# A change to a kernel

A Trainium2 kernel in raw Bass. Each change is traced through the code before it is run; then its result is given, and at the end why.

## The inputs

From the reference program:

~~~python
D_MODEL = 1024
BATCH = 1
SEQ = 256
DEPTH = 2
MOBA_HEADS = 8
HEAD_DIM = D_MODEL // MOBA_HEADS
ROT_DIM = HEAD_DIM // 4
ROPE_THETA = 500000.0
MOBA_BLOCK = 256
MOBA_TOPK = 3
MOBA_Q_CHUNK = 32
DSA_HEADS = 8
DSA_KV_HEADS = 2
DSA_TOPK_MAX = 256
DSA_Q_CHUNK = 128
IDX_HEADS = 8
IDX_DIM = 64
IDX_ROT_DIM = IDX_DIM // 4
D_FF = -(-8 * D_MODEL // (3 * 256)) * 256
MOBA_W = MOBA_HEADS * HEAD_DIM
DSA_QW = DSA_HEADS * HEAD_DIM
DSA_KVW = DSA_KV_HEADS * HEAD_DIM
IDX_QW = IDX_HEADS * IDX_DIM
IN_SIZES = (MOBA_W, MOBA_W, MOBA_W, DSA_QW, DSA_KVW, DSA_KVW, IDX_QW, IDX_DIM, IDX_HEADS, D_MODEL, D_MODEL)
N_IN = 3 * MOBA_W + DSA_QW + 2 * DSA_KVW + IDX_QW + IDX_DIM + IDX_HEADS + 2 * D_MODEL
N_MOD = 6
NORM_EPS = 1e-6
NEG_INF = -1e30
kernel_name = "hybrid_moba_dsa_gated_block"
_drawn_inputs = setup_inputs
def setup_inputs(seed: int = 0) -> dict:
    key = jax.random.key(seed)
    ks = jax.random.split(key, 16)
    f32 = jnp.float32
    x = jax.random.normal(ks[0], (BATCH, SEQ, D_MODEL), f32)
    c = jax.random.normal(ks[1], (BATCH, D_MODEL), f32)
    offset = jax.random.randint(ks[2], (BATCH, 1), 0, 4096, dtype=jnp.int32)
    positions = (offset + jnp.arange(SEQ, dtype=jnp.int32)[None, :]).astype(jnp.int32)
    def nrm(k, shape, fan_in):
        return jax.random.normal(k, shape, f32) * (fan_in ** -0.5)
    def gain(k):
        return 1.0 + 0.05 * jax.random.normal(k, (DEPTH, D_MODEL), f32)
    return {
        "x": x,
        "c": c,
        "positions": positions,
        "w_ada": nrm(ks[3], (DEPTH, D_MODEL, N_MOD * D_MODEL), D_MODEL),
        "b_ada": 0.01 * jax.random.normal(ks[4], (DEPTH, N_MOD * D_MODEL), f32),
        "g_pre_mix": gain(ks[5]),
        "g_post_mix": gain(ks[6]),
        "w_in": nrm(ks[7], (DEPTH, D_MODEL, N_IN), D_MODEL),
        "w_out": nrm(ks[8], (DEPTH, D_MODEL, D_MODEL), D_MODEL),
        "g_pre_ffn": gain(ks[9]),
        "g_post_ffn": gain(ks[10]),
        "w_gate": nrm(ks[11], (DEPTH, D_MODEL, D_FF), D_MODEL),
        "w_up": nrm(ks[12], (DEPTH, D_MODEL, D_FF), D_MODEL),
        "w_down": nrm(ks[13], (DEPTH, D_FF, D_MODEL), D_FF),
    }
def setup_inputs(seed=0):
    import zlib
    import numpy as np
    out = dict(_drawn_inputs(seed))
    spreads = {}
    factors = {}
    for name, (base, spread) in spreads.items():
        noise = np.random.default_rng([zlib.crc32(name.encode()), seed]).standard_normal(out[name].shape)
        drawn = base * np.exp(spread * noise) if base else spread * noise
        out[name] = __import__('jax').numpy.asarray(drawn.astype(out[name].dtype))
    for name, factor in factors.items():
        out[name] = (out[name] * factor).astype(out[name].dtype)
    return out
~~~

## The kernel

This version passes the check below. Parts that the changes do not touch are left out, as marked.

~~~python
from contextlib import ExitStack
import numpy as np
import concourse.bass as bass
from concourse import mybir
P = 128
D = 1024
SEQ = 256
DEPTH = 2
TT = SEQ // P
KT = D // P
DH = 128
HALF = DH // 4 // 2
IH, IDH = 8, 64
IHALF = IDH // 4 // 2
FF = 2816
N_TOP = SEQ // 4
THETA = 500000.0
EPS = 1e-6
# ... lines 19 to 26 left out
N_CHUNK = 15
# ... lines 28 to 30 left out
N_FF = FF // 256
# ... lines 32 to 34 left out
RAW, RING = 3, 5
# ... lines 36 to 50 left out
def down_unit(j):
    return FFN_UNIT + (3 * j + 4 if j < N_FF - 1 else 3 * j + 2)
# ... lines 53 to 78 left out
    return (1, 1, 1, 1, 1, 1, 1, 1, 0, 0, 0), (9,)
def up_splits(j):
# ... lines 81 to 91 stand in the diff
ATTENDED = [(dsa, h + b) for dsa, h in HEAD_CHUNKS for b in range(1 + dsa)]
HEADS = len(ATTENDED)
def hybrid_decoder_trunk(nc, x_in, c_in, pos_in, const_in, w_ada, b_ada, gains, w_stream, out):
    with ExitStack() as ctx:
        def sb(name, shape, dt=F32):
            return ctx.enter_context(nc.sbuf_tensor(name, shape, dt))
        def sem(name):
            return ctx.enter_context(nc.semaphore(name))
        ps = ctx.enter_context(nc.psum_tensor("ps", [P, 8, 512], F32))
        QKT, SCO, PTB, OUT = 4, 5, 6, 7
# ... lines 102 to 108 left out
        mixed = sb("mixed", [P, TT, D])
        scale_t = sb("scale_t", [P, D])
        shift_t = sb("shift_t", [P, D])
        gate_t = sb("gate_t", [P, D])
        acc = sb("acc", [P, D])
# ... lines 114 to 120 stand in the diff
        region = sb("region", [P, 4 * SEQ])
        qiT = region[:, :].rearrange("p (b n) -> p b n", b=4)
# ... lines 123 to 130 left out
        ffn_s = relu[:, :, 0:256]
        score = sb("score", [P, 3 * P])
        keep = sb("keep", [P, 3 * P])
        ffn_m = sb("ffn_m", [P, TT, 256])
        m_hi = sb("m_hi", [P, 2, 2, SEQ], F32R)
        m_lo = sb("m_lo", [P, 2, 2, SEQ], F32R)
# ... lines 137 to 149 left out
        icos_t = sb("icos_t", [P, TT, 2 * IHALF])
        isin_t = sb("isin_t", [P, TT, 2 * IHALF])
        wis = sb("wis", [P, TT, IH])
        gtmp = kiT[:, :].rearrange("p (t n) -> p t n", t=TT)
        max8 = sb("max8", [P, 2, 8])
        ssq = sb("ssq", [P, TT])
        rstd = sb("rstd", [P, TT])
        rms = sb("rms", [P, TT, 2])
        nmax = sb("nmax", [P, 2, TT])
        rsum = sb("rsum", [P, 2, TT])
        rinv = sb("rinv", [P, TT])
# ... lines 161 to 163 left out
        s_raw = [sem(f"raw_landed{i}") for i in range(RAW)]
# ... lines 165 to 172 left out
        s_shift = sem("shift_table")
# ... lines 174 to 177 left out
        s_rstd = sem("rstd_ready")
        s_own_rstd = sem("own_rstd_ready")
# ... lines 180 to 182 left out
        s_pj = sem("pj_copied")
# ... lines 184 to 189 left out
        s_sq = sem("squares_summed")
        s_silu = sem("silu_done")
# ... lines 192 to 198 left out
        s_xup = sem("x_updated")
        s_final = sem("half_result_ready")
        s_m = sem("m_ready")
# ... lines 202 to 207 stand in the diff
        s_used = sem("unit_used")
        s_iT = sem("index_turned")
        s_qT = sem("qk_turned")
        s_logit = sem("index_logits")
# ... lines 212 to 214 left out
        s_turn = sem("act_turned")
        s_y = sem("sublayer_out")
        s_up = sem("up_projected")
        s_adasum = sem("modulation_summed")
        s_fed = sem("shift_piece_used")
        N_MM, N_ROPE, N_QT, N_TURN, N_SPLIT = 2 * N_CHUNK, N_CHUNK, N_CHUNK - 2, 12 + 2 * N_FF, 12 + 2 * N_FF
# ... lines 221 to 223 left out
        def piece_at(n):
            if n < ADA_RING:
                return start_at[n], s_ada[n], 16
# ... lines 227 to 233 stand in the diff
        def is_head(c):
            return FIRST_HEAD <= c < N_CHUNK
# ... lines 236 to 241 left out
            return vhead(c, 1 if is_pair(c) else 0)
        used_units = ([chunk_units(c)[0] for c in range(N_CHUNK) if c != 1] + [OUT_UNIT + i for i in range(KT // 2 - 1)]
                      + sorted([up_unit(j) for j in range(N_FF)] + [down_unit(j) for j in range(N_FF - 1)]))
        N_USED = len(used_units)
        def inverse_rms(engine, link, t, done):
            u, y, e = rms[:, t, 0:1], rstd[:, t:t + 1], rms[:, t, 1:2]
# ... lines 248 to 255 stand in the diff
        def wait_rstd(eng, n):
            if n in OWN_NORMS:
                eng.wait_ge(s_own_rstd, OWN_NORMS.index(n) + 1)
            else:
                eng.wait_ge(s_rstd, POOL_NORMS.index(n) + 1)
        def wait_multiplied(eng, U):
            l, u = U // UNITS, U % UNITS
# ... lines 263 to 269 stand in the diff
                eng.wait_ge(s_y, 4 * l + 4)
            else:
                j = [up_unit(j) + 1 for j in range(N_FF)].index(u)
                eng.wait_ge(s_up, 2 * (l * N_FF + j) + 2)
        block = ctx.enter_context(nc.Block())
        @block.sync
        def _(sp):
            pieces = [0]
            def load_unit(l, u):
# ... lines 279 to 281 left out
                if U >= RAW:
                    sp.wait_ge(s_lo, U - RAW + 1)
                n = unit_cols(U % UNITS)
                sp.dma_start(raw[:, U % RAW, 0:n], w_stream[U // UNITS, U % UNITS, :, 0:n]).then_inc(s_raw[U % RAW], 16)
            def load_pieces(count):
                for _ in range(count):
                    n = START_ORDER[pieces[0]] if pieces[0] < START else pieces[0]
                    l, part = MADE[n // KT]
                    dst, landed, _ = piece_at(n)
# ... lines 291 to 336 left out
        def _(pool):
            links = [0]
            def link(ins):
                ins.then_inc(s_pool, 1)
                links[0] += 1
                pool.wait_ge(s_pool, links[0])
# ... lines 343 to 352 left out
            def finish(n, i, l, which):
                reduce(n, i)
                pool.dma_start(tables[i][:, :], gains[which, l:l + 1, :].broadcast_to([P, D])).then_inc(s_gain, 16)
            def finish_shift(n, done):
                reduce(n, 2)
                nc.gpsimd.tensor_copy(shift_t[:, :], acc[:, :]).then_inc(s_shift, 1)
                pool.wait_ge(s_shift, done)
            def wait_norm_used(n):
                l, mid, of, t = NORMS[n]
                if of == "y":
                    pool.wait_ge(s_xup, 4 * l + (0 if mid else 2) + t + 1)
                else:
                    pool.wait_ge(s_h, 8 * l + (4 if mid else 8) + 2 * t + 2)
            def norm(n):
                if n in OWN_NORMS:
                    return
                t = NORMS[n][3]
                pool.wait_ge(s_sq, n + 1)
                if n > 1:
                    wait_norm_used(last_norm(n))
                inverse_rms(nc.gpsimd, link, t, s_rstd)
            seed(acc, 0, SC1, s_bias0[0])
            seed(gate_t, 0, SH1, s_bias0[1])
            pool.dma_start(scale_t[:, :], gains[0, 0:1, :].broadcast_to([P, D])).then_inc(s_gain0, 16)
            pool.wait_ge(s_const, 32)
            link(nc.gpsimd.tensor_copy(posf[:, :], pos[:, :]))
# ... lines 379 to 407 left out
            for l in range(DEPTH):
# ... lines 409 to 422 left out
                more = l + 1 < DEPTH
                pool.wait_ge(s_xup, 4 * l + 2)
# ... lines 425 to 430 left out
                if more:
                    pool.wait_ge(s_table, 2 + 4 * l + 3)
# ... lines 433 to 440 stand in the diff
                U = l * UNITS + u
                if U >= DEPTH * UNITS:
                    return
                n = unit_cols(U % UNITS)
                act.wait_ge(s_raw[U % RAW], 16 * (U // RAW + 1))
                if U >= RING:
# ... lines 447 to 456 stand in the diff
                    return
                dst = pj[:, c % 3, t, :]
                if c == 1:
                    nc.scalar.activation(dst[:, HALF_QI:2 * HALF_QI], src[:, 0:HALF_QI], ACT.Copy).then_inc(s_pj, 1)
# ... lines 461 to 478 left out
            def softmax_exp(l, v):
# ... lines 480 to 485 left out
                nc.scalar.activation(prob[:, 0:P], sx[:, 0:P], ACT.Exp, bias=nmax[:, v % 2, 0:1], scale=-1.0,
                                     accum_out=rsum[:, v % 2, 0:1])
# ... lines 488 to 520 left out
            def h_hi(l, kind, t):
                for i in range(2):
                    act_hi(l, kind, 2 * t + i, t_hi[:, 4 * i:4 * i + 4, t * P:(t + 1) * P],
                           ps[:, PTB + i, :].rearrange("p (k n) -> p k n", k=4))
            def mix_hi(l, i):
                act_hi(l, "mix", i, m_hi[:, i % 2, :, :], ps[:, QKT, :].rearrange("p (k n) -> p k n", k=2))
            def m_hi_split(l, j, t):
                if j > 1:
                    wait_multiplied(act, l * UNITS + down_unit(j - 2))
                act_hi(l, "m", 2 * j + t, m_hi[:, j % 2, :, t * P:(t + 1) * P],
                       ps[:, PTB + t, 0:256].rearrange("p (k n) -> p k n", k=2))
            def sum_squares(n):
                l, mid, of, t = NORMS[n]
                count = 4 * l + (0 if mid else 2) + t + 1
                if of == "y":
                    act.wait_ge(s_y, count)
                elif l < 0:
                    act.wait_ge(s_x, 16)
                else:
                    act.wait_ge(s_xup, count)
                if n > 1:
                    wait_rstd(act, last_norm(n))
                if n:
                    act.wait_ge(s_sq, n)
                src = x[:, t, :] if of == "x" else ps[:, 2 * t:2 * t + 2, :].rearrange("p b n -> p (b n)")
# ... lines 546 to 575 stand in the diff
                    if s - 1 < N_CHUNK:
                        copy_chunk(l, s - 1, 1)
# ... lines 578 to 597 left out
                    if s >= N_CHUNK:
# ... lines 599 to 608 stand in the diff
                    if j == 1:
                        m_hi_split(l, 0, 1)
                    for t in range(TT):
# ... lines 612 to 628 stand in the diff
            def link(ins):
                ins.then_inc(s_dve, 1)
                links[0] += 1
                dve.wait_ge(s_dve, links[0])
            def split_lo(l, u):
                U = l * UNITS + u
                if U >= DEPTH * UNITS:
                    return
                n = unit_cols(U % UNITS)
                dve.wait_ge(s_hi, U + 1)
                nc.vector.tensor_tensor(w_lo[:, U % RING, 0:n], raw[:, U % RAW, 0:n],
                                        w_hi[:, U % RING, 0:n].bitcast(F32), ALU.subtract).then_inc(s_lo, 1)
            pieces = [0]
            def add_pieces(many):
                for _ in range(many):
# ... lines 644 to 649 left out
                    src, landed, count = piece_at(n)
# ... lines 651 to 656 left out
            def first_scale(half):
                cols = slice(512 * half, 512 * half + 512)
# ... lines 659 to 666 left out
            def rotate(src, dst, heads, width, cos, sin, done):
                half = width // 2
                a = rope_a[:, 0:TT * heads * width].rearrange("p (t h w) -> p t h w", t=TT, h=heads)
                b = rope_b[:, 0:TT * heads * width].rearrange("p (t h w) -> p t h w", t=TT, h=heads)
                for t in range(TT):
# ... lines 672 to 674 left out
                    ins = nc.vector.tensor_tensor(b[:, t], src[:, t], sn, ALU.mult)
                link(ins)
                for t in range(TT):
# ... lines 678 to 682 left out
                    ins = nc.vector.tensor_tensor(x2, a1[:, :, half:], b1[:, :, 0:half], ALU.add)
                ins.then_inc(s_roped, 1)
                dve.wait_ge(s_roped, done)
            def rope(l, c):
# ... lines 687 to 693 stand in the diff
                    link(nc.vector.tensor_copy(kid[:, :, 1, :], kiw[:, :, 0:IDH]))
                    src = kiw[:, :, 0:2 * IHALF].rearrange("p t (h w) -> p t h w", h=1)
                    dst = [(kid[:, t, :, 0:IHALF], kid[:, t, :, IHALF:2 * IHALF]) for t in range(TT)]
# ... lines 697 to 719 left out
            def gate_head(l, c, b):
# ... lines 721 to 729 left out
                for t in range(TT):
                    dst = gtmp[:, t, :] if merge else mixed[:, t, cols]
                    ins = nc.vector.scalar_tensor_tensor(out=dst, in0=ps[:, OUT, t * P:(t + 1) * P],
                                                         scalar=rinv[:, t:t + 1], in1=gates[:, t, :],
                                                         op0=ALU.mult, op1=ALU.mult)
                if merge:
                    link(ins)
                    ins = nc.vector.tensor_tensor(mixed[:, :, cols], mixed[:, :, cols], gtmp, ALU.add)
                ins.then_inc(s_gated, 1)
                dve.wait_ge(s_gated, l * HEADS + v + 1)
            def add_index(l, i):
                dve.wait_ge(s_relu, 4 * l + i + 1)
                for b in range(2):
                    for t, cols in enumerate((slice(0, P), slice(P, 3 * P))):
                        first = i == 0 and b == 0
                        ins = nc.vector.scalar_tensor_tensor(
# ... lines 746 to 761 left out
            def act_lo(l, kind, i, dst, src, hi):
                dve.wait_ge(s_act_hi, l * N_SPLIT + turn_no(kind, i))
                nc.vector.tensor_tensor(dst, src, hi.bitcast(F32), ALU.subtract).then_inc(s_act_lo, 1)
            def h_lo(l, kind, t):
                for i in range(2):
                    at = (slice(None), slice(4 * i, 4 * i + 4), slice(t * P, (t + 1) * P))
                    act_lo(l, kind, 2 * t + i, t_lo[at], ps[:, PTB + i, :].rearrange("p (k n) -> p k n", k=4), t_hi[at])
            def mix_lo(l, i):
                at = (slice(None), i % 2, slice(None), slice(None))
                act_lo(l, "mix", i, m_lo[at], ps[:, QKT, :].rearrange("p (k n) -> p k n", k=2), m_hi[at])
            def m_lo_split(l, j, t):
# ... lines 773 to 797 stand in the diff
            def added(l, mid, t):
                wait_rstd(dve, NORMS.index((l, mid, "y", t)))
                dve.wait_ge(s_dve, made[t])
# ... lines 801 to 831 stand in the diff
            for k in range(KT):
# ... lines 833 to 840 left out
            dve.wait_ge(s_table, 2)
            for t in range(TT):
                scaled(t)
            dve.wait_ge(s_fed, KT)
            normed(-1, False, 0)
            split_lo(0, 0)
            split_lo(0, 1)
            h_lo(0, "h1", 0)
# ... lines 849 to 857 stand in the diff
                        mask_scores(l, vhead(s - 2))
# ... lines 859 to 894 left out
                gate_head(l, c, 0)
# ... lines 896 to 903 stand in the diff
                        split_lo(l, u)
                    add_pieces(max(many - 2, 0))
                    if j == 1:
                        m_lo_split(l, 0, 1)
                    for t in range(TT):
# ... lines 909 to 919 stand in the diff
                    if j:
                        m_lo_split(l, j, 1)
                    split_lo(l, behind[1])
# ... lines 923 to 936 stand in the diff
                if c < 2:
                    if l:
# ... lines 939 to 948 stand in the diff
                        pe.wait_ge(s_act_lo, l * N_SPLIT + turn_no("h1", 2 * t + k // 4))
                    U = l * UNITS + units[k // per]
                    if t == 0 and k % per == 0:
                        pe.wait_ge(s_lo, U + 1)
                    a = (k % per) * cols
                    ins = product(ps[:, bank, 0:cols], t_hi[:, k, t * P:(t + 1) * P], t_lo[:, k, t * P:(t + 1) * P],
# ... lines 955 to 961 stand in the diff
                U = l * UNITS + u
                pe.wait_ge(s_lo, U + 1)
                for n in range(2):
                    for k in range(2):
                        a = k * D + n * 512
                        ins = product(ps[:, 2 * t + n, :], hi[:, k, t * P:(t + 1) * P], lo[:, k, t * P:(t + 1) * P],
                                      w_hi[:, U % RING, a:a + 512], w_lo[:, U % RING, a:a + 512],
                                      first and k == 0, last and k == 1)
                    if between and n == 0:
                        between()
                if last:
                    ins.then_inc(s_y, 1)
                elif t == 1:
                    ins.then_inc(s_used, 1)
            def turn(dst, blocks, signal):
                for i, blk in enumerate(blocks):
                    ins = nc.tensor.transpose(dst[:, i * P:(i + 1) * P], blk, ident)
                ins.then_inc(signal, 1)
            def turn_h(l, kind, t):
                for i in range(2):
# ... lines 982 to 988 stand in the diff
                for i, bank in enumerate((QKT, PTB)):
                    turn(ps[:, bank, :], [pj[:, 1, t, (2 * i + j) * P:(2 * i + j + 1) * P]
# ... lines 991 to 1000 left out
            def index_logits(l, i):
                pe.wait_ge(s_iqk, 3 * l + 3)
                if i:
                    pe.wait_ge(s_relu, 4 * l + i)
                for b, bank in enumerate((SCO, OUT)):
                    rows = slice(IDH * b, IDH * (b + 1))
                    for t in range(TT):
                        ins = nc.tensor.matmul(ps[:, bank, t * P:(2 * t + 1) * P],
                                               qiT[rows, i, t * P:(t + 1) * P], kiT[rows, 0:(t + 1) * P],
                                               start=True, stop=True)
                ins.then_inc(s_logit, 1)
# ... lines 1012 to 1049 left out
            def first_modulation():
                pe.wait_ge(s_wide, 1)
                for k in range(KT):
                    n = KT + k
                    src, landed, count = piece_at(n)
# ... lines 1055 to 1070 left out
            def turn_mixed(l, i):
                pe.wait_ge(s_gated, l * HEADS + 1 + max(v for v, (_, h) in enumerate(ATTENDED) if h // 2 == i))
                if i < 2:
                    pe.wait_ge(s_qkT, l * N_QT + N_QT - 1 + i)
                if i:
                    pe.wait_ge(s_act_lo, l * N_SPLIT + turn_no("mix", i - 1))
                turn(ps[:, QKT, :],
                     [mixed[:, t, (2 * i + k) * P:(2 * i + k + 1) * P] for k in range(2) for t in range(TT)], s_turn)
# ... lines 1079 to 1085 stand in the diff
                    pe.wait_ge(s_m, 2 * (l * N_FF + j - 1) + t + 1)
                for k in range(KT):
                    if j == 0 and k % 4 == 0:
                        pe.wait_ge(s_act_lo, l * N_SPLIT + turn_no("h2", 2 * t + k // 4))
                    U = l * UNITS + up_unit(j) + k // 4
                    if t == 0 and k % 4 == 0:
                        pe.wait_ge(s_lo, U + 1)
                    a = (k % 4) * 512
                    ins = product(ps[:, QKT + t, :], t_hi[:, k, t * P:(t + 1) * P], t_lo[:, k, t * P:(t + 1) * P],
                                  w_hi[:, U % RING, a:a + 512], w_lo[:, U % RING, a:a + 512], k == 0, k == KT - 1)
                    if t == 1 and k == 3:
                        ins.then_inc(s_used, 1)
                    if between and k == TURN_AT:
                        between()
                ins.then_inc(s_up, 1)
            def turn_m(l, j, t):
# ... lines 1102 to 1112 stand in the diff
                if l:
                    fill(SCO, t_hi[:, 0, 0:P], t_hi[:, 0:2, :], 2 * SEQ, FFN_FILL)
                turn_h(l, "h1", 0)
                if l:
                    fill(SCO, m_hi[:, 0, 0, 0:P], m_hi[:, 0, :, :], 2 * SEQ, TURN_FILL)
# ... lines 1118 to 1133 stand in the diff
                        weigh_values(l, s - 3, 1)
                    if is_head(s - 2):
# ... lines 1136 to 1162 left out
                turn_h(l, "h2", 0)
                fill(SCO, m_hi[:, 0, 0, 0:P], m_hi[:, 0, :, :], 2 * SEQ, TURN_FILL)
# ... lines 1165 to 1171 stand in the diff
                    up(l, j, 1)
# ... lines 1173 to 1183 stand in the diff
    f = lambda a: np.asarray(a)
    w_in, w_out, w_gate, w_up, w_down = map(f, (w_in, w_out, w_gate, w_up, w_down))
# ... lines 1186 to 1236 left out
~~~

## The check

Each version is built for the chip and then run in the instruction-level simulator with its race detector on. The run must end, and the outputs must be finite and agree with the reference within bounds. A version can fail by a data race, a semaphore race, a deadlock, NaN or inf, wrong values, a read of memory that it has not written, or a refusal by the build. The simulator fills memory that was never written with NaN and refuses most reads of bytes that still belong to an earlier tile.

## Change 1, to the kernel above

~~~diff
--- before.py
+++ after.py
@@ -81,11 +81,12 @@
     ahead = [OUT_UNIT + 2 + RING, OUT_UNIT + 3 + RING] if j == 0 else [down_unit(j - 2) + RING] if j > 1 else []
     return ahead, [up_unit(j) + RING, up_unit(j) + 1 + RING]
 START_FILL = (5, 5, 18, 11, 0, 8, 0, 4)
-MIXER_FILL, FFN_FILL, TURN_FILL = 16, 23, 4
+MIXER_FILL, FFN_FILL, TURN_FILL = 16, 4, 4
 TURN_AT = 7
 NORMS = [(-1, False, "x", t) for t in range(TT)] + [n for l in range(DEPTH) for n in (
     (l, mid, of, t) for mid in (True, False) for t in range(TT) for of in ("yx" if mid or l + 1 < DEPTH else "y"))]
-OWN_NORMS = [n for n, (l, _, of, t) in enumerate(NORMS) if l >= 0 and of == "x"]
+OWN_NORMS = [n for n, (l, mid, of, t) in enumerate(NORMS)
+             if l >= 0 and (of == "x" or not mid and (t == 0 or l + 1 == DEPTH))]
 POOL_NORMS = [n for n in range(len(NORMS)) if n not in OWN_NORMS]
 def last_norm(n):
     return max((m for m in range(n) if NORMS[m][3] == NORMS[n][3]), default=None)
@@ -114,7 +115,7 @@
         tables = (gate_t, scale_t, shift_t)
         pj = sb("pj", [P, 3, TT, 512])
         hbuf = pj[:, :, :, :].rearrange("p b t n -> p b (t n)")
-        junk = hbuf[:, 2, :]
+        junk = mixed[:, 0, :]
         kiw = sb("kiw", [P, TT, SMALL])
         kid = sb("kid", [P, TT, 2, IDH])
         kiT = sb("kiT", [P, SEQ])
@@ -202,6 +203,7 @@
         s_adause = sem("ada_used")
         s_table = sem("table_made")
         s_dve = sem("dve_chain")
+        s_scaled = sem("x_scaled_on_pool")
         s_ones = sem("ones_set")
         s_wide = sem("wide_c_made")
         s_mm = sem("projected")
@@ -227,7 +229,9 @@
             if n < START - ADA_RING:
                 return start_at[n], s_pro[n - ADA_RING], 16
             return ada[:, n % ADA_RING, :], s_ada[n % ADA_RING], 16 * (2 + (n - START + ADA_RING) // ADA_RING)
-        def mm_no(c, t):
+        def mm_no(l, c, t):
+            if l and c < 3:
+                return 3 * t + c + 1
             return 2 * t + c + 1 if c < 2 else 2 * c + t + 1
         def turn_no(kind, i):
             return {"h1": 0, "mix": 4, "h2": 8, "m": 12}[kind] + i + 1
@@ -248,8 +252,12 @@
             link(engine.tensor_scalar(u, ssq[:, t:t + 1], EPS, 0.5, ALU.add, ALU.mult))
             link(engine.tensor_scalar(y.bitcast(I32), u.bitcast(I32), -0.5, RSQRT_BITS, ALU.mult, ALU.add))
             for step in range(NEWTON):
-                link(engine.tensor_scalar(e, y, u, y, ALU.mult, ALU.mult))
-                ins = engine.tensor_scalar(y, e, 1.5, y, ALU.subtract, ALU.mult)
+                if engine is nc.vector:
+                    link(engine.scalar_tensor_tensor(out=e, in0=y, scalar=u, in1=y, op0=ALU.mult, op1=ALU.mult))
+                    ins = engine.scalar_tensor_tensor(out=y, in0=e, scalar=1.5, in1=y, op0=ALU.subtract, op1=ALU.mult)
+                else:
+                    link(engine.tensor_scalar(e, y, u, y, ALU.mult, ALU.mult))
+                    ins = engine.tensor_scalar(y, e, 1.5, y, ALU.subtract, ALU.mult)
                 if step < NEWTON - 1:
                     link(ins)
             ins.then_inc(done, 1)
@@ -263,7 +271,7 @@
             if u in used_units:
                 eng.wait_ge(s_used, l * N_USED + used_units.index(u) + 1)
             elif u < OUT_UNIT:
-                eng.wait_ge(s_mm, l * N_MM + mm_no(u // 2, 1))
+                eng.wait_ge(s_mm, l * N_MM + mm_no(l, u // 2, 1))
             elif u == FFN_UNIT - 1:
                 eng.wait_ge(s_y, 4 * l + 2)
             elif u == UNITS - 1:
@@ -433,8 +441,13 @@
                     finish(n + 4, 1, l + 1, 0)
                     pool.wait_ge(s_table, 2 + 4 * l + 4)
                     finish_shift(n + 5, 2 * l + 2)
-                for i in range(6 + 8 * l, min(10 + 8 * l, len(NORMS))):
-                    norm(i)
+                if more:
+                    pool.wait_ge(s_table, 2 + 4 * l + 4)
+                    for t in range(TT):
+                        norm(NORMS.index((l, False, "y", t)))
+                        pool.wait_ge(s_xup, 4 * l + 2 + t + 1)
+                        nc.gpsimd.tensor_tensor(hbuf[:, 2 * t, :], x[:, t, :], scale_t[:, :],
+                                                ALU.mult).then_inc(s_scaled, 1)
         @block.scalar
         def _(act):
             def split_hi(l, u):
@@ -447,10 +460,8 @@
                     wait_multiplied(act, U - RING)
                 nc.scalar.activation(w_hi[:, U % RING, 0:n], raw[:, U % RAW, 0:n], ACT.Copy).then_inc(s_hi, 1)
             def copy_chunk(l, c, t):
-                act.wait_ge(s_mm, l * N_MM + mm_no(c, t))
+                act.wait_ge(s_mm, l * N_MM + mm_no(l, c, t))
                 src = ps[:, (c % 2) + 2 * t, :]
-                if c < 2:
-                    act.wait_ge(s_turn, l * N_TURN + turn_no("h1", 3))
                 if c == 0:
                     nc.scalar.activation(kiw[:, t, :], src[:, 0:SMALL], ACT.Copy)
                     nc.scalar.activation(pj[:, 1, t, 0:HALF_QI], src[:, SMALL:FIRST_COLS[0]], ACT.Copy).then_inc(s_pj, 1)
@@ -546,30 +557,59 @@
                 dst = junk if l >= 0 else ps[:, 0:2, :].rearrange("p b n -> p (b n)")
                 nc.scalar.activation(dst, src, ACT.Square, scale=float(D) ** -0.5,
                                      accum_out=ssq[:, t:t + 1]).then_inc(s_sq, 1)
-            def border(l, mid):
-                to, kind = (l, "h2") if mid else (l + 1, "h1")
-                own = [n for n, norm in enumerate(NORMS) if norm[:2] == (l, mid)]
-                for n in own:
-                    if l >= 0 and NORMS[n][2:] == ("x", 1):
-                        h_hi(to, kind, 0)
-                    sum_squares(n)
-                if l >= 0 and to < DEPTH:
-                    h_hi(to, kind, 1)
+            def middle(l):
+                sum_squares(NORMS.index((l, True, "y", 0)))
+                sum_squares(NORMS.index((l, True, "x", 0)))
+                sum_squares(NORMS.index((l, True, "y", 1)))
+                h_hi(l, "h2", 0)
+                sum_squares(NORMS.index((l, True, "x", 1)))
+                h_hi(l, "h2", 1)
             act.wait_ge(s_c, 16)
             nc.scalar.activation(cs[:, :], cT[:, :], ACT.Silu).then_inc(s_cs, 1)
             act.wait_ge(s_ang, 1)
             nc.scalar.activation(ang[:, 4:6], ang[:, 2:4], ACT.Sin).then_inc(s_sin, 1)
-            border(-1, False)
+            for t in range(TT):
+                sum_squares(t)
             for u in range(RAW - 1):
                 split_hi(0, u)
             h_hi(0, "h1", 0)
             split_hi(0, RAW - 1)
             h_hi(0, "h1", 1)
+            def silu(l, j, t):
+                n = l * N_FF + j
+                act.wait_ge(s_up, 2 * n + t + 1)
+                if n:
+                    act.wait_ge(s_m, 2 * n + t - 1)
+                nc.scalar.activation(ffn_s[:, t, :], ps[:, QKT + t, 0:256], ACT.Silu).then_inc(s_silu, 1)
+            def last_block(l):
+                j, more = N_FF - 1, l + 1 < DEPTH
+                ahead, behind = up_splits(j)
+                split_hi(l, ahead[0])
+                silu(l, j, 0)
+                m_hi_split(l, j, 0)
+                sum_squares(NORMS.index((l, False, "y", 0)))
+                split_hi(l, behind[0])
+                if more:
+                    sum_squares(NORMS.index((l, False, "x", 0)))
+                silu(l, j, 1)
+                m_hi_split(l, j, 1)
+                split_hi(l, behind[1])
+                if more:
+                    h_hi(l + 1, "h1", 0)
+                sum_squares(NORMS.index((l, False, "y", 1)))
+                if more:
+                    split_hi(l + 1, RAW)
+                    split_hi(l + 1, RAW + 1)
+                    copy_chunk(l + 1, 0, 0)
+                    sum_squares(NORMS.index((l, False, "x", 1)))
+                    copy_chunk(l + 1, 1, 0)
+                    h_hi(l + 1, "h1", 1)
+                    copy_chunk(l + 1, 2, 0)
+            copy_chunk(0, 0, 0)
+            for u in range(RAW, RING):
+                split_hi(0, u)
+            copy_chunk(0, 1, 0)
             for l in range(DEPTH):
-                copy_chunk(l, 0, 0)
-                for u in range(RAW, RING):
-                    split_hi(l, u)
-                copy_chunk(l, 1, 0)
                 for s in range(2, N_CHUNK + 3):
                     if s == 2:
                         copy_chunk(l, 0, 1)
@@ -599,10 +639,10 @@
                         split_hi(l, SPLITS[s][-1])
                     if s in (3, 4):
                         rectify(l, 2 * (s - 3) + 1)
-                    if s < N_CHUNK:
+                    if s < N_CHUNK and (s > 2 or l == 0):
                         copy_chunk(l, s, 0)
-                border(l, True)
-                for j in range(N_FF):
+                middle(l)
+                for j in range(N_FF - 1):
                     ahead, behind = up_splits(j)
                     for u in ahead[:1]:
                         split_hi(l, u)
@@ -612,17 +652,13 @@
                         if t:
                             for u in ahead[1:]:
                                 split_hi(l, u)
-                        act.wait_ge(s_up, 2 * (l * N_FF + j) + t + 1)
-                        n = l * N_FF + j
-                        if n:
-                            act.wait_ge(s_m, 2 * n + t - 1)
-                        nc.scalar.activation(ffn_s[:, t, :], ps[:, QKT + t, 0:256], ACT.Silu).then_inc(s_silu, 1)
+                        silu(l, j, t)
                     m_hi_split(l, j, 0)
                     split_hi(l, behind[0])
                     if j:
                         m_hi_split(l, j, 1)
                     split_hi(l, behind[1])
-                border(l, False)
+                last_block(l)
         @block.vector
         def _(dve):
             links = [0]
@@ -687,7 +723,7 @@
                 done = l * N_ROPE + c + 1
                 if c == 0 and l == 0:
                     dve.wait_ge(s_rope_t, 1)
-                dve.wait_ge(s_pj, l * N_MM + (3 if c == 0 else 2 * c + 2))
+                dve.wait_ge(s_pj, l * N_MM + mm_no(l, c, 1))
                 if c == 0:
                     nc.vector.tensor_scalar(wis[:, :, :], kiw[:, :, IDH:], float(IH) ** -0.5, None, ALU.mult)
                     nc.vector.tensor_copy(kid[:, :, 0, :], kiw[:, :, 0:IDH])
@@ -773,25 +809,28 @@
                 at = (slice(None), j % 2, slice(None), slice(t * P, (t + 1) * P))
                 act_lo(l, "m", 2 * j + t, m_lo[at], ps[:, PTB + t, 0:256].rearrange("p (k n) -> p k n", k=2), m_hi[at])
             def scaled(t):
-                nc.vector.tensor_tensor(hbuf[:, t, :], x[:, t, :], scale_t[:, :], ALU.mult).then_inc(s_dve, 1)
+                nc.vector.tensor_tensor(hbuf[:, 2 * t, :], x[:, t, :], scale_t[:, :], ALU.mult).then_inc(s_dve, 1)
                 links[0] += 1
                 made[t] = links[0]
             def normed(l, mid, t):
-                n = NORMS.index((l, mid, "x", t))
-                if n in OWN_NORMS:
-                    dve.wait_ge(s_sq, n + 1)
-                    inverse_rms(nc.vector, link, t, s_own_rstd)
-                wait_rstd(dve, n)
-                dve.wait_ge(s_dve, made[t])
+                wait_rstd(dve, NORMS.index((l, mid, "x", t)))
+                if mid or l < 0:
+                    dve.wait_ge(s_dve, made[t])
+                else:
+                    dve.wait_ge(s_scaled, TT * l + t + 1)
                 for i in range(2):
                     cols = slice(512 * i, 512 * i + 512)
                     shift = shift_t[:, cols] if l >= 0 else ps[:, QKT + i, :]
-                    nc.vector.scalar_tensor_tensor(out=hbuf[:, t, cols], in0=hbuf[:, t, cols],
+                    nc.vector.scalar_tensor_tensor(out=hbuf[:, 2 * t, cols], in0=hbuf[:, 2 * t, cols],
                                                    scalar=rstd[:, t:t + 1], in1=shift,
                                                    op0=ALU.mult, op1=ALU.add).then_inc(s_h, 1)
+            def own_rstd(l, mid, of, t):
+                n = NORMS.index((l, mid, of, t))
+                dve.wait_ge(s_sq, n + 1)
+                inverse_rms(nc.vector, link, t, s_own_rstd)
             def gated(l, mid, t):
-                dve.wait_ge(s_sq, NORMS.index((l, mid, "y", t)) + 1)
-                nc.vector.tensor_tensor(hbuf[:, t, :], ps[:, 2 * t:2 * t + 2, :].rearrange("p b n -> p (b n)"),
+                dve.wait_ge(s_y, 4 * l + (0 if mid else 2) + t + 1)
+                nc.vector.tensor_tensor(hbuf[:, 2 * t, :], ps[:, 2 * t:2 * t + 2, :].rearrange("p b n -> p (b n)"),
                                         gate_t[:, :], ALU.mult).then_inc(s_dve, 1)
                 links[0] += 1
                 made[t] = links[0]
@@ -801,31 +840,64 @@
                 if not mid and l + 1 == DEPTH:
                     for i in range(2):
                         cols = slice(512 * i, 512 * i + 512)
-                        nc.vector.scalar_tensor_tensor(out=x[:, t, cols], in0=hbuf[:, t, cols], scalar=rstd[:, t:t + 1],
+                        nc.vector.scalar_tensor_tensor(out=x[:, t, cols], in0=hbuf[:, 2 * t, cols], scalar=rstd[:, t:t + 1],
                                                        in1=x[:, t, cols], op0=ALU.mult, op1=ALU.add).then_inc(s_final, 1)
                     return
-                nc.vector.scalar_tensor_tensor(out=x[:, t, :], in0=hbuf[:, t, :], scalar=rstd[:, t:t + 1],
+                nc.vector.scalar_tensor_tensor(out=x[:, t, :], in0=hbuf[:, 2 * t, :], scalar=rstd[:, t:t + 1],
                                                in1=x[:, t, :], op0=ALU.mult, op1=ALU.add).then_inc(s_xup, 1)
                 dve.wait_ge(s_xup, 4 * l + (0 if mid else 2) + t + 1)
             made = [0, 0]
-            def border(l, mid):
-                to, kind = (l, "h2") if mid else (l + 1, "h1")
-                more = to < DEPTH
-                gated(l, mid, 0)
-                added(l, mid, 0)
+            def middle(l):
+                gated(l, True, 0)
+                added(l, True, 0)
+                dve.wait_ge(s_table, 2 + 4 * l + 2)
+                scaled(0)
+                dve.wait_ge(s_shift, 2 * l + 1)
+                own_rstd(l, True, "x", 0)
+                normed(l, True, 0)
+                gated(l, True, 1)
+                h_lo(l, "h2", 0)
+                added(l, True, 1)
+                scaled(1)
+                own_rstd(l, True, "x", 1)
+                normed(l, True, 1)
+                h_lo(l, "h2", 1)
+            def gate_up(l, j, t):
+                dve.wait_ge(s_silu, 2 * (l * N_FF + j) + t + 1)
+                if j:
+                    dve.wait_ge(s_turn, l * N_TURN + turn_no("m", 2 * (j - 1) + t))
+                nc.vector.tensor_tensor(ffn_m[:, t, :], ffn_s[:, t, :], ps[:, QKT + t, 256:512],
+                                        ALU.mult).then_inc(s_m, 1)
+            def last_block(l):
+                j, more = N_FF - 1, l + 1 < DEPTH
+                ahead, behind = up_splits(j)
+                split_lo(l, ahead[0])
+                gate_up(l, j, 0)
+                m_lo_split(l, j, 0)
+                gated(l, False, 0)
+                own_rstd(l, False, "y", 0)
+                added(l, False, 0)
+                split_lo(l, behind[0])
+                gate_up(l, j, 1)
                 if more:
-                    dve.wait_ge(s_table, 2 + 4 * l + (2 if mid else 4))
-                    scaled(0)
-                    dve.wait_ge(s_shift, 2 * l + (1 if mid else 2))
-                    normed(l, mid, 0)
-                gated(l, mid, 1)
+                    own_rstd(l, False, "x", 0)
+                m_lo_split(l, j, 1)
                 if more:
-                    h_lo(to, kind, 0)
-                added(l, mid, 1)
+                    dve.wait_ge(s_shift, 2 * l + 2)
+                    normed(l, False, 0)
+                    h_lo(l + 1, "h1", 0)
+                    split_lo(l, behind[1])
+                gated(l, False, 1)
                 if more:
-                    scaled(1)
-                    normed(l, mid, 1)
-                    h_lo(to, kind, 1)
+                    split_lo(l + 1, RAW)
+                else:
+                    own_rstd(l, False, "y", 1)
+                added(l, False, 1)
+                if more:
+                    split_lo(l + 1, RAW + 1)
+                    own_rstd(l, False, "x", 1)
+                    normed(l, False, 1)
+                    h_lo(l + 1, "h1", 1)
             nc.vector.memset(ones[:, :], 1.0).then_inc(s_ones, 1)
             dve.wait_ge(s_ones, 1)
             dve.wait_ge(s_cs, 1)
@@ -849,9 +921,9 @@
             normed(-1, False, 1)
             split_lo(0, 2)
             h_lo(0, "h1", 1)
+            for u in range(RAW, RING):
+                split_lo(0, u)
             for l in range(DEPTH):
-                for u in range(RAW, RING):
-                    split_lo(l, u)
                 add_pieces(sum(MIX_PIECES[1]))
                 for s in range(2, N_CHUNK + 1):
                     if is_head(s - 2):
@@ -896,8 +968,8 @@
                 mix_lo(l, 3)
                 split_lo(l, SPLITS[N_CHUNK + 1][0])
                 split_lo(l, SPLITS[N_CHUNK + 2][0])
-                border(l, True)
-                for j in range(N_FF):
+                middle(l)
+                for j in range(N_FF - 1):
                     ahead, behind = up_splits(j)
                     many = ffn_pieces(l)[0][j]
                     for u in ahead[:1]:
@@ -909,11 +981,7 @@
                         if t:
                             for u in ahead[1:]:
                                 split_lo(l, u)
-                        dve.wait_ge(s_silu, 2 * (l * N_FF + j) + t + 1)
-                        if j:
-                            dve.wait_ge(s_turn, l * N_TURN + turn_no("m", 2 * (j - 1) + t))
-                        nc.vector.tensor_tensor(ffn_m[:, t, :], ffn_s[:, t, :], ps[:, QKT + t, 256:512],
-                                                ALU.mult).then_inc(s_m, 1)
+                        gate_up(l, j, t)
                     m_lo_split(l, j, 0)
                     split_lo(l, behind[0])
                     add_pieces(min(many, 1))
@@ -923,14 +991,14 @@
                     add_pieces(many > 1)
                     if j in ffn_pieces(l)[1]:
                         make_table(4 * l + 3 + ffn_pieces(l)[1].index(j))
-                border(l, False)
+                last_block(l)
         @block.tensor
         def _(pe):
             def product(dst, hi, lo, w_h, w_l, first, last):
                 nc.tensor.matmul(dst, hi, w_h, start=first, stop=False)
                 nc.tensor.matmul(dst, hi, w_l, start=False, stop=False)
                 return nc.tensor.matmul(dst, lo, w_h, start=False, stop=last)
-            def project(l, c, t, between=None):
+            def project(l, c, t, between=None, at=KT // 2 - 1):
                 units = chunk_units(c)
                 cols = FIRST_COLS[c] if c < 2 else 512
                 bank = (c % 2) + 2 * t
@@ -939,10 +1007,8 @@
                         pe.wait_ge(s_xup, 4 * l - 1 + t)
                     else:
                         pe.wait_ge(s_table, 2)
-                elif c == 2:
-                    pe.wait_ge(s_pj, l * N_MM + 1 + 2 * t)
                 else:
-                    pe.wait_ge(s_pj, l * N_MM + mm_no(c - 2, t))
+                    pe.wait_ge(s_pj, l * N_MM + mm_no(l, c - 2, t))
                 per = KT // len(units)
                 for k in range(KT):
                     if c == 0 and k % 4 == 0:
@@ -955,7 +1021,7 @@
                                   w_hi[:, U % RING, a:a + cols], w_lo[:, U % RING, a:a + cols], k == 0, k == KT - 1)
                     if t == 1 and k == per - 1 < KT - 1:
                         ins.then_inc(s_used, 1)
-                    if between and k == KT // 2 - 1:
+                    if between and k == at:
                         between()
                 ins.then_inc(s_mm, 1)
             def down(l, u, t, hi, lo, first, last, between=None):
@@ -982,7 +1048,7 @@
                     pe.wait_ge(s_h, 8 * l + (0 if kind == "h1" else 4) + 2 * t + i + 1)
                     if t:
                         pe.wait_ge(s_act_lo, l * N_SPLIT + turn_no(kind, i))
-                    turn(ps[:, PTB + i, :], [hbuf[:, t, (4 * i + k) * P:(4 * i + k + 1) * P] for k in range(4)], s_turn)
+                    turn(ps[:, PTB + i, :], [hbuf[:, 2 * t, (4 * i + k) * P:(4 * i + k + 1) * P] for k in range(4)], s_turn)
             def turn_index(l):
                 pe.wait_ge(s_roped, l * N_ROPE + 2)
                 turn(ps[:, OUT, :], [kid[:, t, :, :].rearrange("p a n -> p (a n)") for t in range(TT)], s_iT)
@@ -1079,7 +1145,7 @@
             def out_unit(l, i, t, between=None):
                 pe.wait_ge(s_act_lo, l * N_SPLIT + turn_no("mix", i))
                 if i == 0:
-                    pe.wait_ge(s_pj, l * N_MM + mm_no(N_CHUNK - 1, t))
+                    pe.wait_ge(s_pj, l * N_MM + mm_no(l, N_CHUNK - 1, t))
                 down(l, OUT_UNIT + i, t, m_hi[:, i % 2], m_lo[:, i % 2], i == 0, i == KT // 2 - 1, between)
             def up(l, j, t, between=None):
                 if j:
@@ -1102,11 +1168,11 @@
                 pe.wait_ge(s_m, 2 * (l * N_FF + j) + t + 1)
                 pe.wait_ge(s_act_lo, l * N_SPLIT + (turn_no("m", 2 * (j - 1) + t) if j else turn_no("h2", 2 + t)))
                 turn(ps[:, PTB + t, :], [ffn_m[:, t, k * P:(k + 1) * P] for k in range(2)], s_turn)
-            def down_chunk(l, j, t):
+            def down_chunk(l, j, t, between=None):
                 pe.wait_ge(s_act_lo, l * N_SPLIT + turn_no("m", 2 * j + t))
                 if j == 0:
                     pe.wait_ge(s_xup, 4 * l + 1 + t)
-                down(l, down_unit(j), t, m_hi[:, j % 2], m_lo[:, j % 2], j == 0, j == N_FF - 1)
+                down(l, down_unit(j), t, m_hi[:, j % 2], m_lo[:, j % 2], j == 0, j == N_FF - 1, between)
             first_modulation()
             pe.wait_ge(s_const, 32)
             for l in range(DEPTH):
@@ -1118,16 +1184,26 @@
                 else:
                     fill(2, ones[:, :], ones[:, :], P, 14)
                 project(l, 0, 0)
-                project(l, 1, 0, lambda: turn_h(l, "h1", 1))
+                if l:
+                    project(l, 1, 0)
+                    project(l, 2, 0, lambda: turn_h(l, "h1", 1), KT - 2)
+                else:
+                    project(l, 1, 0, lambda: turn_h(l, "h1", 1))
                 project(l, 0, 1)
                 project(l, 1, 1)
                 for s in range(2, N_CHUNK + 2):
-                    if s < N_CHUNK:
+                    if s == 2:
+                        project(l, 2, 1 if l else 0)
+                    elif s == 3 and l:
+                        project(l, s, 0, lambda: index_logits(l, 0))
+                    elif s < N_CHUNK:
                         project(l, s, 0)
                     else:
                         out_unit(l, s - N_CHUNK, 0)
                     if s == 2:
                         turn_index(l)
+                        if l:
+                            continue
                     elif s - 1 < N_CHUNK:
                         turn_qk(l, s - 1)
                     if is_pair(s - 3):
@@ -1165,7 +1241,7 @@
                 up(l, 0, 0, lambda: turn_h(l, "h2", 1))
                 up(l, 0, 1)
                 turn_m(l, 0, 0)
-                for j in range(1, N_FF):
+                for j in range(1, N_FF - 1):
                     up(l, j, 0)
                     if j == 1:
                         turn_m(l, 0, 1)
@@ -1173,11 +1249,11 @@
                     turn_m(l, j, 0)
                     down_chunk(l, j - 1, 0)
                     turn_m(l, j, 1)
-                    if j < N_FF - 1:
-                        down_chunk(l, j - 1, 1)
-                down_chunk(l, N_FF - 1, 0)
-                for j in (N_FF - 2, N_FF - 1):
-                    down_chunk(l, j, 1)
+                    down_chunk(l, j - 1, 1)
+                for t in range(TT):
+                    up(l, N_FF - 1, t)
+                    down_chunk(l, N_FF - 2, t, lambda: turn_m(l, N_FF - 1, t))
+                    down_chunk(l, N_FF - 1, t)
 _INS = ("x_in", "c_in", "pos_in", "const_in", "w_ada", "b_ada", "gains", "w_stream")
 def laid_out(x, c, positions, w_ada, b_ada, g_pre_mix, g_post_mix, w_in, w_out, g_pre_ffn, g_post_ffn,
              w_gate, w_up, w_down):
~~~

### Trace

1. Hunks in order.
   - Fill counts change (FFN_FILL 23 to 4). OWN_NORMS gains the final-border y norms.
   - `junk` moves to `mixed[:, 0, :]`. Semaphore `s_scaled` is new.
   - `mm_no` takes `l` and gives layer 1 the order 3t+c+1 for c<3. `inverse_rms` on Vector uses `scalar_tensor_tensor`.
   - Pool now multiplies x by `scale_t` into `hbuf[:, 2*t, :]`.
   - `copy_chunk` loses its wait for h1 turn 3. Scalar gets `middle`, `silu`, `last_block`, and the chunk 0-2 copies for layer 1.
   - Vector: `hbuf[:, t]` becomes `hbuf[:, 2*t]`, `gated` waits on `s_y` instead of `s_sq`, and `own_rstd`, `gate_up`, `last_block` are new.
   - Tensor: layer 1 runs project(2,0) early, the last FFN block runs per t, and index_logits(1,0) moves inside project(3,0).

2. Norm numbering. NORMS: 0,1 start; 2..5 are layer 0 mid y0,x0,y1,x1; 6..9 border y0,x0,y1,x1; 10..13 layer 1 mid; 14,15 final y0,y1. OWN = 3,5,6,7,9,11,13,14,15 and POOL = 0,1,2,4,8,10,12. Vector calls own_rstd as x0,x1 (3,5), y0,x0 (6,7), x1 (9), 11, 13, 14, 15, so `s_own_rstd` counts rise in list order. Pool's n=8 gives `s_rstd` = 5. Scalar sums y0,x0,y1,x1, matching `act.wait_ge(s_sq, n)`. The counts agree.

3. Does any rstd or rms write overtake a reader? norm(8) on Pool waits for `last_norm` = 5, meaning s_h ≥ 0+4+2+2 = 8, after the normed that read rstd[:,1]. own_rstd x0 follows added, which waits on s_xup. own_rstd y0 follows the h2 chain through `h_lo`. own_rstd x1 follows added(0,False,1), which waited on Pool's n=8. These are ordered.

4. `hbuf` slots. pj is [P,3,TT,512], so hbuf[:,0] and [:,2] are pj slots 0 and 2. copy_chunk c=0 and c=1 write kiw and pj slot 1, no longer an h slot, so the removed turn wait protected nothing that remains. copy_chunk(1,2,0) writes slot 2, but follows h_hi(1,"h1",1), which needs the turns that read hbuf[:,2]. Chunk 3 writes slot 0, turned earlier still. The start-piece addresses are left out, so any alias there is not judged.

5. Pool's multiply. It waits on s_table 2+4l+4 and then `s_xup, 4*l+2+t+1`: 3 for t=0, 4 for t=1. added(0,False,t) makes that increment after reading hbuf[:,2t] and writing x. normed waits `s_scaled, TT*l+t+1` = 1, 2 and rstd. Operands are SBUF, legal for GpSimd. Readers of scale_t finish before s_h rises, because normed follows s_scaled.

6. `junk` in mixed. In the middle, s_y 4l+1 follows out_unit(3,0), so all turn_mixed reads are over. Gate writes in layer 1 come on Vector after own_rstd (0,F,x,1), which waited s_sq ≥ 10. The last scratch write of the border is therefore done.

7. Last FFN block, N_FF = 11. down_unit(9) and (10) are FFN units 31 and 32; up_splits(9) supplies 31 and 32, while up_splits(10) supplies 33, 34, 35, the next layer's units 0, 1, 2. Tensor runs up(10,0), down(9,0) with turn_m(10,0) inside, down(10,0), then the same for t=1. The `s_used` increments stay up(10) before down(9), as sorted in used_units. turn_m(10,0) needs gate_up(10,0), which needs silu(10,0), which needs s_up of up(10,0): all precede it. For t=1, split_hi(34) waits for unit 29 at k=3 of up(10,1), whose only cross wait is gate_up(9,1). No cycle.

8. add_pieces is absent from `last_block`. The visible tuple ends in 0 for j=10 and names table position 9; the other branch is left out. In the visible branch nothing is dropped.

9. Layer 1 start. project(0,0) waits s_xup ≥ 3, by which time Scalar's squares and Vector's gated have read banks 0 and 1. project(2,0) reuses bank 0 after s_pj +1 and needs units 3, 4, split after s_y 4 and before normed(0,False,1). turn_h(h1,1) at k=6 waits s_h 12, which depends on sum x1 on Scalar; that sits after copy_chunk(1,0,0) only, whose project is complete. copy_chunk(1,1,0) needs project(1,0), also earlier. No cycle.

10. s_pj order in layer 1: (0,0),(1,0),(2,0),(0,1),(1,1),(2,1),(3,0) gives 1..7, matching mm_no. rope waits 4 and 5 for c=0, 1. In layer 0, values 3 and 4 equal the old ones. In layer 1, project(3,0) waits 2, project(2,1) waits 4.

11. The moved index_logits waits on s_iqk 3l+3 after turn_index. At k=3 only the first unit of chunk 3 is needed. The Scalar placement of rectify(1,0) and the rest of the skipped s=2 body are left out, so no cycle can be shown there.

12. `gated` now waits only on `s_y, 4*l+(0 if mid else 2)+t+1`. Does it collide? Scalar's sum_squares reads the same banks 2t and 2t+1 after the same s_y, so the two reads are unordered. The Trainium skill's PSUM page says ScalarE and VectorE reads of one bank and quadrant at once raise PSUM_COLLISION on silicon. Here neither access changes bytes, so no value is at stake in a model ordering accesses by data. The check's race is between accesses that include a bank conflict, so this place stays open as a risk. Writers are ordered: project waits s_xup, down_chunk(0) waits s_xup 4l+1+t.

13. New operands: scalar_tensor_tensor on [P,1] columns with same partitions and pointer scalars, updated in place elementwise with links between. This is legal and gives the same arithmetic.

14. Forecast: waits, counts and buffer lifetimes close on the printed lines. The riskiest new access is the unordered Scalar and Vector read of banks 2t and 2t+1, read against read, with writers held off by s_xup. If the detector counts reads, the failure is a bank conflict; otherwise the version passes.

Verdict before the run: it passes the check (chance of passing: 64 in 100).

### Result

The version failed with a data race.

~~~text
PsumBankConflict: PSUM bank conflict (core 0): Activation READ(ps) and the earlier DVE READ(ps) both use PSUM bank 0, partitions 0-31, and nothing orders them: the earlier instruction is DVE instruction #405 and engine Activation is only synchronized with DVE instructions through #402.
Prior Instruction I-2815 : DVE TensorTensor wait:S[sublayer_out]>=1 out=[dt.float32@pj_set:[[3072, 128], [1, 1024]]] in=[dt.float32@ps_set:[[4096, 128], [1, 1024]], dt.float32@gate_t_set:[[1024, 128], [1, 1024]]] op=AluOpType.mult  update:S[dve_chain]++1
Current Instruction I-1212 : ACT Activation wait:S[squares_summed]>=2 out=[dt.float32@mixed_set:[[2048, 128], [1, 1024]], dt.float32@ssq_set:[[2, 128], [1, 1]]] in=[dt.float32@ps_set:[[4096, 128], [1, 1024]], 0, 0.03125, 0] func=ActivationFunctionType.Square  update:S[squares_summed]++1
~~~

## Trying a fix

Step 12 found it. ACT I-1212, waiting for squares_summed 2, is `sum_squares(2)`; DVE I-2815, waiting for sublayer_out 1, is `gated(0, True, 0)`. Both read bank 0. The changed first line of `gated` dropped the s_sq wait; restoring that wait orders all four border reads.

~~~diff
--- before.py
+++ after.py
@@ -830,5 +830,5 @@
                 inverse_rms(nc.vector, link, t, s_own_rstd)
             def gated(l, mid, t):
-                dve.wait_ge(s_y, 4 * l + (0 if mid else 2) + t + 1)
+                dve.wait_ge(s_sq, NORMS.index((l, mid, "y", t)) + 1)
                 nc.vector.tensor_tensor(hbuf[:, 2 * t, :], ps[:, 2 * t:2 * t + 2, :].rearrange("p b n -> p (b n)"),
                                         gate_t[:, :], ALU.mult).then_inc(s_dve, 1)
~~~

The square reads a half's two banks and then raises s_sq, so `gated` reads after it. At each t = 0, `added` or `own_rstd` soon needs that count anyway. At t = 1, the square needs only Vector work placed before `gated`, so no cycle appears. The risk left is a fault in layer 1's start, which the stopped run may not have reached: the moved `index_logits`, the early `project(2, 0)` and bodies that are left out. Chance of passing: 77 in 100.

The patched version passed the check.

The run confirms that the restored `s_sq` wait clears the conflict, and that no later fault stops layer 1, where the forecast still saw risk; the patched version was not run on a chip. It cures the fault by ordering the two readers. It gives up one line of the change, and with it the overlap of the gate multiply with the square over the same two banks. An order the other way round, in which Scalar's square waits for the gate multiply, was not tried.

## Why change 1 failed

Two engines that read one PSUM bank and quadrant need an order between them even though neither changes a byte. The rule comes from the check's bank-conflict test and from the PSUM page of the Trainium skill, which measured a ScalarE read against a VectorE read. Before the change, Vector waited until `s_sq` reached n + 1, so Scalar's read was complete. A chip would be harmed wherever the reads overlap (not run).

The trace in hindsight. Step 12 found the exact pair, then left it open with "neither access changes bytes, so no value is at stake in a model ordering accesses by data". The PSUM page cited in the same step includes two reads and says that colliding readers mostly get wrong data, so values are at stake on silicon.

The removed line `dve.wait_ge(s_sq, NORMS.index((l, mid, "y", t)) + 1)` showed what had ordered the two engines. Once it was gone, the same increment of `s_y` met both `act.wait_ge(s_y, count)` and the new Vector wait. The same exposure stood at `gated(l, True, 1)` and at both calls of `gated(l, False, t)` in `last_block`. All of them go through the one line that the patched version restores.

Step 14 carried the error into the verdict by making the failure conditional on "If the detector counts reads". Step 12's claim that writers are held off is true, but does not bear on this pair.

To carry over. When a change swaps a wait on one reader's completion for a wait on the producer, check whether ScalarE and VectorE can now both read the same PSUM bank and quadrant. Two unordered reads there are a conflict, not a harmless overlap.
